# A change to a kernel

A Trainium2 kernel in raw Bass. Each change is traced through the code before it is run; then its result is given, and at the end why.

## The inputs

From the reference program:

~~~python
D_MODEL = 1024
BATCH = 1
SEQ = 1024
DEPTH = 1
DEC_BATCH = 8
DEC_SEQ = 16
PAST_LEN = 256
CHUNK = 64
QBLK = 128
H_A = 8
DH_A = 64
FOX_W = H_A * DH_A
H_B = 4
DK_B = 128
DV_B = 256
GLA_K = H_B * DK_B
GLA_V = H_B * DV_B
GLA_RANK = 16
GLA_TAU = 16
D_FF = 2816
CONV_W = 3
PLE_DIM = 256
LN_EPS = 1e-5
ALPHA = (2 * DEPTH) ** 0.25
BETA = (8 * DEPTH) ** -0.25
IN_SIZES = (FOX_W, FOX_W, FOX_W, H_A, GLA_K, GLA_K, GLA_V, GLA_V, GLA_RANK, D_MODEL, D_MODEL)
D_IN = FOX_W * 3 + H_A + GLA_K * 2 + GLA_V * 2 + GLA_RANK + D_MODEL * 2
kernel_name = "fox_gla_convffn_deepnorm_stream_step"
_drawn_inputs = setup_inputs
def setup_inputs(seed: int = 0) -> dict:
    key = jax.random.key(seed)
    ks = jax.random.split(key, 32)
    def nrm(k, shape, scale):
        return jax.random.normal(k, shape, jnp.float32) * scale
    D = D_MODEL
    return {
        "x_prompt": nrm(ks[0], (BATCH, SEQ, D), 1.0),
        "x_sample": nrm(ks[1], (DEC_BATCH, DEC_SEQ, D), 1.0),
        "cache_fox_k": nrm(ks[2], (DEPTH, DEC_BATCH, PAST_LEN, H_A, DH_A), 1.0),
        "cache_fox_v": nrm(ks[3], (DEPTH, DEC_BATCH, PAST_LEN, H_A, DH_A), 1.0),
        "cache_fox_logf": jax.nn.log_sigmoid(nrm(ks[4], (DEPTH, DEC_BATCH, PAST_LEN, H_A), 1.0) + 3.0),
        "state_gla": nrm(ks[5], (DEPTH, DEC_BATCH, H_B, DK_B, DV_B), 0.1),
        "cache_ffn_conv": nrm(ks[6], (DEPTH, DEC_BATCH, CONV_W - 1, 2 * D_FF), 1.0),
        "p_prompt": nrm(ks[7], (DEPTH, BATCH, SEQ, PLE_DIM), 1.0),
        "p_sample": nrm(ks[8], (DEPTH, DEC_BATCH, DEC_SEQ, PLE_DIM), 1.0),
        "w_in": nrm(ks[9], (DEPTH, D, D_IN), D ** -0.5),
        "b_fgate": jax.random.uniform(ks[10], (DEPTH, H_A), jnp.float32, 1.0, 4.0),
        "w_a2": nrm(ks[11], (DEPTH, GLA_RANK, GLA_K), GLA_RANK ** -0.5),
        "b_a2": nrm(ks[12], (DEPTH, GLA_K), 0.1),
        "g_gla": 1.0 + nrm(ks[13], (DEPTH, GLA_V), 0.05),
        "w_a_out": nrm(ks[14], (DEPTH, FOX_W, D), FOX_W ** -0.5),
        "w_b_out": nrm(ks[15], (DEPTH, GLA_V, D), GLA_V ** -0.5),
        "w_o": nrm(ks[16], (DEPTH, D, D), D ** -0.5 * BETA),
        "ln1_g": 1.0 + nrm(ks[17], (DEPTH, D), 0.05),
        "ln1_b": nrm(ks[18], (DEPTH, D), 0.02),
        "w_up": nrm(ks[19], (DEPTH, D, 2 * D_FF), D ** -0.5),
        "conv_w": nrm(ks[20], (DEPTH, CONV_W, 2 * D_FF), CONV_W ** -0.5),
        "conv_b": nrm(ks[21], (DEPTH, 2 * D_FF), 0.02),
        "w_down": nrm(ks[22], (DEPTH, D_FF, D), D_FF ** -0.5 * BETA),
        "ln2_g": 1.0 + nrm(ks[23], (DEPTH, D), 0.05),
        "ln2_b": nrm(ks[24], (DEPTH, D), 0.02),
        "w_pl": nrm(ks[25], (DEPTH, PLE_DIM, D), PLE_DIM ** -0.5 * BETA),
        "w_plg": nrm(ks[26], (DEPTH, D, D), D ** -0.5),
        "ln3_g": 1.0 + nrm(ks[27], (DEPTH, D), 0.05),
        "ln3_b": nrm(ks[28], (DEPTH, D), 0.02),
    }
def setup_inputs(seed=0):
    import zlib
    import numpy as np
    out = dict(_drawn_inputs(seed))
    spreads = {}
    factors = {'cache_fox_logf': 6.366,
     'state_gla': 3.613,
     'g_gla': 6.581,
     'ln1_b': 2.852,
     'conv_b': 6.448,
     'ln2_b': 2.945,
     'ln3_b': 2.741}
    for name, (base, spread) in spreads.items():
        noise = np.random.default_rng([zlib.crc32(name.encode()), seed]).standard_normal(out[name].shape)
        drawn = base * np.exp(spread * noise) if base else spread * noise
        out[name] = __import__('jax').numpy.asarray(drawn.astype(out[name].dtype))
    for name, factor in factors.items():
        out[name] = (out[name] * factor).astype(out[name].dtype)
    return out
~~~

## The kernel

This version passes the check below. Parts that the changes do not touch are left out, as marked.

~~~python
from contextlib import ExitStack
import numpy as np
# ... lines 3 to 8 stand in the diff
AX = mybir.AxisListType
P = 128
D = 1024
KT = D // P
SEQ, DEC_B, DEC_T = 1024, 8, 16
PAST = 256
T = SEQ + DEC_B * DEC_T
NP = SEQ // P
NT = T // P
THIRD = T // 3
H_A, DH = 8, 64
H_B, DK, DV = 4, 128, 256
RANK, TAU = 16, 16
D_FF, PLE = 2816, 256
NC_FF = D_FF // P
LN_EPS = 1e-5
ALPHA = 2.0 ** 0.25
NEG = -1e30
O_Q, O_K, O_V, O_F = 0, 512, 1024, 1536
# ... lines 28 to 35 stand in the diff
C_CAUSAL = C_LEV + 7 * P
C_NEG1 = C_CAUSAL + P
C_NHALF = C_NEG1 + 1
C_BM = C_NHALF + 1
C_ONE = C_BM + DEC_B
C_KEEP = C_ONE + 1
# ... lines 42 to 70 left out
def build(nc, x_prompt, x_sample, cache_fox_k, cache_fox_v, cache_fox_logf, state_gla, cache_ffn_conv,
          p_prompt, p_sample, w_in, b_fgate, w_a2, b_a2, g_gla, w_a_out, w_b_out, w_o, ln1_g, ln1_b,
          w_up, conv_w, conv_b, w_down, ln2_g, ln2_b, w_pl, w_plg, ln3_g, ln3_b, consts,
          y_p, y_s, fk_p, fv_p, fl_p, st_p, cv_p, fk_s, fv_s, fl_s, st_s, cv_s):
    ctx = ExitStack()
# ... lines 76 to 82 stand in the diff
            n = int(np.prod(dims))
            assert off + n <= M_ALL, (off, n)
            v = sb[0:parts, off:off + n]
            if len(dims) == 2:
                v = v.rearrange("p (a b) -> p a b", a=dims[0])
            if len(dims) == 3:
                v = v.rearrange("p (a b c) -> p a b c", a=dims[0], b=dims[1])
            return v
        off = {}
        def place(base, *items):
            for name, n in items:
                off[name] = base
                base += n
            return base
        e0 = place(0, ("keep", C_KEEP + 5), ("cw", 176), ("cacheT", 704), ("cols", 192), ("stat", 256))
        e0 = place(e0, ("ring", W_SLOTS * 1024), ("xT", 9216), ("oaT", 4608))
# ... lines 99 to 110 left out
        eb = place(e0, ("qb", 1152), ("kb", 1152), ("zb", 1152), ("b", 1152), ("qs", 1152), ("X", 2 * 1152),
                   ("ks", 1152), ("AT", 1152), ("vb", 2304), ("St", 768), ("S0", 2048), ("ktok", 1024),
                   ("ksm", 1024), ("qsm", 1152), ("on", 768), ("scan", 1152), ("a1T", 1152), ("wa2", 512),
# ... lines 114 to 129 stand in the diff
        causal = keep[:, C_CAUSAL:C_CAUSAL + P]
        neg1, nhalf, one = keep[:, C_NEG1:C_NEG1 + 1], keep[:, C_NHALF:C_NHALF + 1], keep[:, C_ONE:C_ONE + 1]
        bmask = keep[:, C_BM:C_BM + DEC_B]
# ... lines 133 to 139 left out
        xT = at(off["xT"], KT, T)
        ring = at(off["ring"], W_SLOTS, KT * P).rearrange("p s (k c) -> p s k c", k=KT)
        oaT = at(off["oaT"], 4, T)
# ... lines 143 to 154 left out
        cwT = at(off["cw"], 4, 44)
        cacheT = at(off["cacheT"], 44, 16)
# ... lines 157 to 174 left out
        AT = at(off["AT"], T)
# ... lines 176 to 182 left out
        wa1 = at(off["wa1"], KT, RANK)
        sq = at(off["sq"], 256)
        obT = at(off["obT"], 8, T)
# ... lines 186 to 201 stand in the diff
        def take(pe, key):
            n = len(turn)
            turn[key] = n
            if n >= 4:
                pe.wait_ge(free[n % 4], n // 4)
            return ps[:, n % 4, :]
        def filled(key):
            return full[turn[key] % 4]
        def drained(key):
            return free[turn[key] % 4]
        def count(key):
            return turn[key] // 4 + 1
        def product(eng, key):
            eng.wait_ge(filled(key), count(key))
            return ps[:, turn[key] % 4, :]
        def copied(eng, *keys):
            last = {}
            for k in keys:
                last[turn[k] % 4] = max(last.get(turn[k] % 4, 0), count(k))
            for s, v in last.items():
                eng.wait_ge(free[s], v)
        def past_pe(eng, *keys):
            last = {}
            for k in keys:
# ... lines 226 to 231 stand in the diff
        for j in range(4):
            chunks.append((("qa", j), *w_cols(w_in, O_Q + j * P)))
# ... lines 234 to 244 left out
        for j in range(KT):
            chunks.append((("ga", j), *w_cols(w_in, O_GA + j * P)))
            chunks.append((("gb", j), *w_cols(w_in, O_GB + j * P)))
            chunks.append((("ya", j), *w_cols(w_a_out, j * P, 4)))
            chunks.append((("yb", j), *w_cols(w_b_out, j * P)))
# ... lines 250 to 255 stand in the diff
        def weights(pe, name):
            n = w_index[name]
            pe.wait_ge(w_in_sem[n % W_SLOTS], 16 * (n // W_SLOTS + 1))
# ... lines 259 to 267 left out
        s_s0 = sem("state_in")
# ... lines 269 to 275 stand in the diff
        s_ok = [sem(f"k_stored{i}") for i in range(2)]
        s_ov = sem("v_stored")
# ... lines 278 to 284 stand in the diff
        s_pool = sem("pool_step")
# ... lines 286 to 307 left out
        s_mt = sem("merged_ready")
# ... lines 309 to 311 left out
        s_lrs = sem("ln_rstd_ready")
# ... lines 313 to 331 stand in the diff
            mm, tr = pe.matmul, pe.transpose
            def chain(out, pairs):
                for n, (l, r) in enumerate(pairs):
                    m = mm(out, l, r, start=(n == 0), stop=(n == len(pairs) - 1))
                return m
            def thirds(key, chunk, rhs, kt=KT, lhs=None):
                w = weights(pe, chunk) if lhs is None else lhs
                for g in range(3):
                    o = take(pe, (*key, g))
                    t = slice(g * THIRD, (g + 1) * THIRD)
                    m = chain(o[0:w.shape[-1], 0:THIRD], [(w[:, k, :], rhs[:, k, t]) for k in range(kt)])
                    m.then_inc(filled((*key, g)), 1)
                if chunk is not None:
                    w_last[chunk] = (*key, 2)
# ... lines 346 to 578 left out
            def turn_x1(n):
# ... lines 580 to 583 left out
                m.then_inc(filled(("x1T", n)), 1)
            pe.wait_ge(s_mt, 3 * KT)
            for n in range(NT):
# ... lines 587 to 590 left out
                m.then_inc(filled(("wo", n)), 1)
                if n >= 1:
# ... lines 593 to 604 stand in the diff
                for k in range(KT):
                    m = tr(o[:, k * P:(k + 1) * P], x1[:, n, k * P:(k + 1) * P], ident)
                m.then_inc(filled(("x2T", n)), 1)
                pe.wait_ge(s_pin[n % 2], 16 * (n // 2 + 1))
                o = take(pe, ("pT", n))
                for k in range(2):
                    m = tr(o[:, k * P:(k + 1) * P], pin[:, n % 2, k * P:(k + 1) * P], ident)
# ... lines 612 to 643 stand in the diff
                    embed_turn(n + 1)
                embed(n)
        @block.scalar
        def _(act):
            steps = [0]
            def link(ins):
                steps[0] += 1
                ins.then_inc(s_act, 1)
                act.wait_ge(s_act, steps[0])
            def copy(out, in_, scale=1.0):
                return act.activation(out, in_, ACT.Copy, scale=scale)
# ... lines 655 to 787 left out
            for j in range(KT):
                for g in range(3):
                    n = 3 * j + g
                    if n >= 2:
                        act.wait_ge(s_mt, n - 1)
                    for q, name in enumerate(("ga", "gb")):
                        o = product(act, (name, j, g))
# ... lines 795 to 837 stand in the diff
                    turn_in(n + 1)
                o = product(act, ("pg", n))
                if n >= 2:
                    copied(act, ("pp", n - 2))
                act.activation(sge[:, n % 2, :], o, ACT.Sigmoid).then_inc(drained(("pg", n)), 1)
        @block.vector
        def _(dve):
            steps = [0]
            def link(ins):
                steps[0] += 1
                ins.then_inc(s_dve, 1)
                dve.wait_ge(s_dve, steps[0])
            def stt(out, in0, scalar, in1, op0, op1):
                return dve.scalar_tensor_tensor(out=out, in0=in0, scalar=scalar, in1=in1, op0=op0, op1=op1)
            def rows(ap, n, w):
                return ap.rearrange("p (n w) -> p n w", w=w)[:, 0:n]
# ... lines 854 to 858 left out
            dve.tensor_copy(cwT, o[:, 0:176].rearrange("p (a c) -> p a c", a=4)).then_inc(drained("cwT"), 1)
# ... lines 860 to 886 left out
                dve.tensor_copy(kst[:, n % 2, :], o[:, 0:512]).then_inc(drained(("kt", n)), 1)
# ... lines 888 to 962 left out
            for h in range(H_B):
# ... lines 964 to 1048 left out
                for c in range(4):
                    o = product(dve, ("us", h, c))
                    for b in range(2):
                        v = S0[:, 2 * c + b, :]
                        ins = stt(v, v, dl[:, 8 + 2 * c + b:9 + 2 * c + b], o[:, b * DV:(b + 1) * DV], ALU.mult, ALU.add)
# ... lines 1054 to 1065 left out
            def stats(z):
                q = norms[0] % 4
                for c in range(2):
                    ins = dve.bn_stats(bnst[:, q, c * 6:(c + 1) * 6], z[:, c * 512:(c + 1) * 512])
# ... lines 1070 to 1072 left out
            def normed(z, out, gain, bias):
                q = (norms[0] - 1) % 4
                dve.wait_ge(s_lrs, norms[0])
# ... lines 1076 to 1081 stand in the diff
                o = product(dve, ("wo", n))
                z = x1[:, n, :]
                stt(z, xin[:, n % 2, :], ALPHA, o, ALU.mult, ALU.add).then_inc(drained(("wo", n)), 1)
# ... lines 1085 to 1134 stand in the diff
                    dve.wait_ge(s_oy[n % 3], 16 * (n // 3))
                z = z3[:, n % 3, :]
                dve.tensor_tensor(z, o, sge[:, n % 2, :], ALU.mult).then_inc(drained(("pp", n)), 1)
# ... lines 1138 to 1140 left out
                normed(z, z, g3, b3).then_inc(s_y, 1)
        @block.gpsimd
        def _(pool):
# ... lines 1144 to 1151 left out
            for n in range(NT):
                copied(pool, ("kt", n))
                dst = rows_p(fk_p)[n * P:(n + 1) * P, :] if n < NP else rows_s(fk_s)
# ... lines 1155 to 1194 left out
            for j in range(KT):
                for g in range(3):
                    n = 3 * j + g
                    copied(pool, ("ya", j, g), ("yb", j, g))
                    pool.tensor_tensor(mT[:, j, g * THIRD:(g + 1) * THIRD], sg[:, n % 2, 2, :], sg[:, n % 2, 3, :], ALU.add)\
                        .then_inc(s_mt, 1)
            norms = [0]
            def row_rstd():
                i = norms[0]
                q = i % 4
                norms[0] += 1
                pool.wait_ge(s_var, i + 1)
# ... lines 1207 to 1236 stand in the diff
                dst = y_p[0, n * P:(n + 1) * P, :] if n < NP else y_s.rearrange("b t d -> (b t) d")
# ... lines 1238 to 1245 stand in the diff
            pool.wait_ge(s_ol, 32)
        @block.sync
        def _(sp):
            def load(n):
# ... lines 1250 to 1256 stand in the diff
                sp.dma_start(dst, v.partition_broadcast(P)).then_inc(s, 16)
            sp.dma_start(keep, consts[:, 0:C_KEEP]).then_inc(s_const, 16)
            for n in range(3):
                sp.dma_start(xs[:, n, :], tokens(x_prompt[0], x_sample, n)).then_inc(s_x[n % 3], 16)
            with nc.allow_non_contiguous_dma(reason="small columns"):
                sp.dma_start(bfg, b_fgate.rearrange("o h -> h o")).then_inc(s_small, 16)
                sp.dma_start(wf, w_in[0].rearrange("(k p) n -> p k n", p=P)[:, :, O_F:O_F + H_A]).then_inc(s_small, 16)
                sp.dma_start(cvst, cache_ffn_conv[0].rearrange("b r c -> (b r) c")).then_inc(s_cv, 16)
                sp.dma_start(cwst[:, 0:3, :], conv_w[0].rearrange("j (c p) -> c j p", p=P)).then_inc(s_cv, 16)
                sp.dma_start(cwst[:, 3, :], conv_b[0].rearrange("(c p) -> c p", p=P)).then_inc(s_cv, 16)
# ... lines 1267 to 1280 left out
            for b in range(DEC_B):
                if b >= 2:
                    past_pe(sp, ("spv", b - 2))
                for dst, src in ((kp, cache_fox_k), (vp, cache_fox_v)):
                    sp.dma_start(dst[:, b % 2, :].rearrange("p (n c) -> p n c", n=2),
                                 src[0, b].rearrange("(n p) h d -> p n (h d)", p=P)).then_inc(s_kv[b % 2], 16)
            copied(sp, ("soT", DEC_B - 1), ("soT", DEC_B - 2), ("spv", DEC_B - 1))
            sp.dma_start(wa2, w_a2[0]).then_inc(s_b, 16)
            with nc.allow_non_contiguous_dma(reason="16 columns"):
                sp.dma_start(wa1, w_in[0].rearrange("(k p) n -> p k n", p=P)[:, :, O_A1:O_A1 + RANK]).then_inc(s_b, 16)
            sp.dma_start(scanm, consts[:, C_SCAN:C_ALL]).then_inc(s_b, 16)
            first_up = w_index[("uv", 0)]
            for n in range(16, first_up + 4):
                load(n)
                if n == w_index[("yb", 1)]:
# ... lines 1296 to 1323 stand in the diff
_INS = ["x_prompt", "x_sample", "cache_fox_k", "cache_fox_v", "cache_fox_logf", "state_gla", "cache_ffn_conv",
# ... lines 1325 to 1346 left out
~~~

## The check

Each version is built for the chip and then run in the instruction-level simulator with its race detector on. The run must end, and the outputs must be finite and agree with the reference within bounds. A version can fail by a data race, a semaphore race, a deadlock, NaN or inf, wrong values, a read of memory that it has not written, or a refusal by the build. The simulator fills memory that was never written with NaN and refuses most reads of bytes that still belong to an earlier tile. The race detector takes semaphore waits and drains, with what follows from them, as order. Queue order serves between TensorE's matmuls and transposes, except in the row-tile case below; on another engine it does not order a compute instruction's write after an earlier compute instruction's read, whatever the distance. It also counts as data races, when nothing orders them, two engines on one PSUM bank and 32-partition quadrant, reads included; two matmuls from different row tiles of one tiling mode into one bank and quadrant; and two Pool instructions in which different Q7 cores both read or both write the same 16 partitions, the cores being counted from each operand's start partition. A wait on an engine's compute instruction covers its earlier compute instructions. Most reads of SBUF or PSUM bytes last written under another tensor's name are refused, padding included.

## Change 1, to the kernel above

~~~diff
--- before.py
+++ after.py
@@ -3,6 +3,7 @@
 import concourse.bass as bass
 from concourse import mybir
 F32 = mybir.dt.float32
+F32R = mybir.dt.float32r
 U32 = mybir.dt.uint32
 ALU = mybir.AluOpType
 ACT = mybir.ActivationFunctionType
@@ -28,8 +29,6 @@
 O_QB, O_KB, O_VB, O_RB = 1544, 2056, 2568, 3592
 O_A1, O_GA, O_GB = 4616, 4632, 5656
 HALVES = [64, 32, 16, 8, 4, 2, 1]
-FF_GROUPS = [8, 8, 6]
-GROUP_STARTS = [sum(FF_GROUPS[:g]) for g in range(len(FF_GROUPS) + 1)]
 W_SLOTS = 4
 C_ID = 0
 C_LEV = C_ID + P
@@ -76,7 +75,8 @@
     with ctx:
         def sem(name):
             return ctx.enter_context(nc.semaphore(name))
-        M_ALL = 52900
+        M_ALL = 53200
+        SB_BASE = (nc.sbuf_base + 31) // 32 * 32
         sb = ctx.enter_context(nc.sbuf_tensor("sb", [P, M_ALL], F32))
         ps = ctx.enter_context(nc.psum_tensor("ps", [P, 4, 1024], F32))
         def at(off, *dims, parts=P):
@@ -114,16 +114,29 @@
                    ("wa1", 128), ("sq", 256))
         assert eb <= off["obT"], (eb, off["obT"])
         place(e0, ("mT", 9216), ("wo", 8192), ("sg", 4 * 384 * 2))
-        off["x1T"], off["x1"] = off["xT"], off["obT"]
-        place(off["oaT"], ("xin", 2048), ("g1", 1024), ("b1", 1024))
-        place(e0, ("hT", 9216), ("wd", 8192), ("U", 4680))
-        assert off["U"] + 4680 <= off["x1"]
-        place(off["oaT"], ("y", 2340), ("cn", 72), ("cno", 512))
-        off["plg"] = off["x1T"]
-        place(off["U"], ("g2", 1024), ("b2", 1024), ("g3", 1024), ("b3", 1024))
-        place(off["oaT"], ("pl", 2048))
-        place(off["oaT"] + 3072, ("pin", 512), ("pT", 512))
-        place(off["hT"], ("x2T", 2048), ("sge", 2048), ("z3", 3072))
+        off["x1"] = off["obT"]
+        place(off["sg"], ("xin", 2048), ("g1", 1024), ("b1", 1024))
+        assert off["b1"] + 1024 <= off["x1"]
+        off["x1h"], off["x1l"] = off["xT"], off["mT"]
+        off["hh"], off["hl"] = off["oaT"], off["oaT"] + 2304
+        ee = place(off["wo"], ("ringh", 4096), ("wdr", 2048), ("wdh", 2048), ("U", 2344), ("y", 2344), ("cn", 72),
+                   ("cno", 256))
+        assert ee <= off["x1"]
+        off["plgr"], off["plgh"] = off["x1h"], off["x1l"]
+        off["plr"], off["plh"] = off["oaT"], off["oaT"] + 2048
+        place(off["wo"], ("g2", 1024), ("b2", 1024), ("g3", 1024), ("b3", 1024), ("x2h", 2048), ("x2l", 2048),
+              ("sge", 2048), ("z3", 3072))
+        place(off["ring"], ("pin", 512), ("pTh", 512), ("pTl", 512))
+        def named(name, base, *dims, kind=F32):
+            t = nc.alloc_sbuf_tensor_at(name, [P, int(np.prod(dims))], kind, offset=SB_BASE + 4 * base)
+            v = t[:, :]
+            if len(dims) == 2:
+                v = v.rearrange("p (a b) -> p a b", a=dims[0])
+            if len(dims) == 3:
+                v = v.rearrange("p (a b c) -> p a b c", a=dims[0], b=dims[1])
+            return v
+        def rounded(name, base, *dims):
+            return named(name, base, *dims, kind=F32R)
         keep = at(off["keep"], C_KEEP)
         ident = keep[:, C_ID:C_ID + P]
         levm = keep[:, C_LEV:C_LEV + 7 * P].bitcast(U32)
@@ -186,16 +199,25 @@
         mT = at(off["mT"], KT, T)
         wo = at(off["wo"], KT, D)
         sg = at(off["sg"], 2, 4, 384)
-        x1T, x1 = at(off["x1T"], KT, T), at(off["x1"], NT, D)
+        x1 = at(off["x1"], NT, D)
+        x1h, x1l = rounded("x1_hi", off["x1h"], KT, T), rounded("x1_lo", off["x1l"], KT, T)
         xin, g1, b1 = at(off["xin"], 2, D), at(off["g1"], D), at(off["b1"], D)
-        hT, wd = at(off["hT"], 8, T), at(off["wd"], 8, D)
-        U = at(off["U"], 2, 2, 1170)
-        y = at(off["y"], 2, 1170)
-        cn, cno = at(off["cn"], 2, 2, 18), at(off["cno"], 2, 256, parts=18)
-        plg, pl = at(off["plg"], KT, D), at(off["pl"], 2, D)
+        rawu = named("up_raw", off["ring"], 2, 2, KT * P).rearrange("p e v (k c) -> p e v k c", k=KT)
+        wuh = rounded("up_hi", off["ringh"], 2, 2, KT * P).rearrange("p e v (k c) -> p e v k c", k=KT)
+        wul = rounded("up_lo", off["ring"], 2, 2, KT * P).rearrange("p e v (k c) -> p e v k c", k=KT)
+        rawd = named("down_raw", off["wdr"], 2, D)
+        wdh, wdl = rounded("down_hi", off["wdh"], 2, D), rounded("down_lo", off["wdr"], 2, D)
+        hh, hl = rounded("h_hi", off["hh"], 2, T), rounded("h_lo", off["hl"], 2, T)
+        U, y = at(off["U"], 2, 1170), named("convolved_halves", off["y"], 2, 1170)
+        cn, cno = at(off["cn"], 2, 18), at(off["cno"], 256, parts=18)
+        rplg, rpl = named("plg_raw", off["plgr"], KT, D), named("pl_raw", off["plr"], 2, D)
+        plgh, plgl = rounded("plg_hi", off["plgh"], KT, D), rounded("plg_lo", off["plgr"], KT, D)
+        plh, pll = rounded("pl_hi", off["plh"], 2, D), rounded("pl_lo", off["plr"], 2, D)
         g2, b2, g3, b3 = (at(off[n], D) for n in ("g2", "b2", "g3", "b3"))
-        pin, pT = at(off["pin"], 2, PLE), at(off["pT"], 2, 2, P)
-        x2T, sge, z3 = at(off["x2T"], 2, KT, P), at(off["sge"], 2, D), at(off["z3"], 3, D)
+        pin = at(off["pin"], 2, PLE)
+        pTh, pTl = rounded("p_hi", off["pTh"], 2, 2, P), rounded("p_lo", off["pTl"], 2, 2, P)
+        x2h, x2l = rounded("x2_hi", off["x2h"], 2, KT, P), rounded("x2_lo", off["x2l"], 2, KT, P)
+        sge, z3 = at(off["sge"], 2, D), at(off["z3"], 3, D)
         full = [sem(f"psum_full{s}") for s in range(4)]
         free = [sem(f"psum_free{s}") for s in range(4)]
         turn = {}
@@ -226,6 +248,18 @@
                 last[turn[k] % 4] = max(last.get(turn[k] % 4, 0), count(k))
             for s, v in last.items():
                 eng.wait_ge(full[s], v)
+        bank = ps.rearrange("p s (a c) -> p (s a) c", a=2)
+        up_full = [sem(f"up_full{s}") for s in range(4)]
+        up_free = [sem(f"up_free{s}") for s in range(4)]
+        dn_full = [sem(f"down_full{s}") for s in range(3)]
+        dn_free = [sem(f"down_free{s}") for s in range(3)]
+        cn_full, cn_free = sem("new_columns_full"), sem("new_columns_free")
+        def up_use(j, d, v, g):
+            n = 6 * d + 3 * v + g
+            return n % 4, 3 * j + n // 4
+        def dn_use(j, d, w):
+            n = 18 * d + w
+            return n % 3, 12 * j + n // 3
         chunks = []
         def w_cols(w, c0, kt=KT):
             return w[0].rearrange("(k p) n -> p k n", p=P)[:, :, c0:c0 + P], kt
@@ -250,6 +284,7 @@
         for c in range(NC_FF):
             chunks.append((("uv", c), *w_cols(w_up, c * P)))
             chunks.append((("ug", c), *w_cols(w_up, D_FF + c * P)))
+        UP_ROUND = sum(1 for c in chunks if c[0][0] not in ("uv", "ug")) // W_SLOTS
         w_index = {c[0]: n for n, c in enumerate(chunks)}
         w_last = {}
         w_in_sem = [sem(f"weights_in{s}") for s in range(W_SLOTS)]
@@ -269,7 +304,6 @@
         s_wo = sem("wo_in")
         s_g1 = sem("ln1_in")
         s_xin = [sem(f"x_again_in{i}") for i in range(2)]
-        s_wd = sem("wdown_in")
         s_ple = sem("embedding_weights_in")
         s_pin = [sem(f"p_in{i}") for i in range(2)]
         s_o = sem("stores_done")
@@ -278,7 +312,7 @@
         s_ol = sem("logf_stored")
         s_cols = sem("gla_columns_in")
         s_ost = sem("state_stored")
-        s_ocn = [sem(f"conv_stored{i}") for i in range(2)]
+        s_ocn = sem("conv_stored")
         s_oy = [sem(f"y_stored{i}") for i in range(3)]
         s_dve = sem("dve_step")
         s_act = sem("act_step")
@@ -313,19 +347,30 @@
         s_x1 = sem("x1_ready")
         s_u0 = sem("U_cleared")
         s_up = sem("cache_columns_ready")
-        s_ygt = sem("conv_gate_ready")
+        s_conv = sem("convolved")
+        s_cv1 = sem("convolved_tap0")
+        s_cv2 = sem("convolved_tap1")
+        s_g2 = sem("ln23_in")
         s_gel = sem("gelu_ready")
-        s_cnr = sem("conv_new_ready")
-        s_hT = sem("h_ready")
+        s_cg = sem("U_read")
+        s_hm = sem("h_ready")
+        s_hh = sem("h_hi_ready")
+        s_hl = sem("h_lo_ready")
+        s_wh = sem("up_hi_ready")
+        s_wl = sem("up_lo_ready")
+        s_dh = sem("down_hi_ready")
+        s_dl = sem("down_lo_ready")
+        s_wdi = [sem(f"down_in{i}") for i in range(2)]
+        s_xh = sem("x1_hi_ready")
+        s_xa = sem("x1_scaled")
+        s_ph = sem("plg_hi_ready")
+        s_pl = sem("plg_lo_ready")
+        s_x2h = sem("x2_hi_ready")
         s_x2 = sem("x2_ready")
         s_y = sem("y_ready")
         block = ctx.enter_context(nc.Block())
-        def store_new(eng, c):
-            copied(eng, ("cn", c))
-            src = cno[:, c % 2, :].rearrange("r (v p) -> r v p", v=2)
-            for rows_, dst in (((0, 2), cv_p[0, 0]), ((2, 18), cv_s[0].rearrange("b r c -> (b r) c"))):
-                eng.dma_start(dst.rearrange("r (v c) -> r v c", v=2)[:, :, c * P:(c + 1) * P], src[rows_[0]:rows_[1]])\
-                    .then_inc(s_ocn[c % 2], 16)
+        def split3(hi_w, lo_w, hi_x, lo_x):
+            return [(hi_w, hi_x), (hi_w, lo_x), (lo_w, hi_x)]
         UNITS = [(h, i) for h in range(H_A) for i in reversed(range(NP))]
         @block.tensor
         def _(pe):
@@ -593,12 +638,51 @@
                     turn_x1(n - 1)
             turn_x1(NT - 1)
             copied(pe, *[("x1T", n) for n in range(NT)])
-            def turn_new(c):
-                pe.wait_ge(s_cnr, c + 1)
-                o = take(pe, ("cn", c))
+            pe.wait_ge(s_xh, NT)
+            copied(pe, *[("wo", n) for n in range(NT)])
+            def up(j, d):
                 for v in range(2):
-                    m = tr(o[0:18, v * P:(v + 1) * P], cn[:, c % 2, v, :], ident)
-                m.then_inc(filled(("cn", c)), 1)
+                    pe.wait_ge(s_wl, 4 * j + 2 * d + v + 1)
+                    for g in range(3):
+                        b, n = up_use(j, d, v, g)
+                        t = slice(g * THIRD, (g + 1) * THIRD)
+                        pe.wait_ge(up_free[b], n)
+                        pairs = []
+                        for k in range(KT):
+                            pairs += split3(wuh[:, d % 2, v, k, :], wul[:, d % 2, v, k, :], x1h[:, k, t], x1l[:, k, t])
+                        chain(bank[:, b, 0:THIRD], pairs).then_inc(up_full[b], 1)
+            def new_columns(j, d):
+                pe.wait_ge(s_cg, 4 * j + 2 * d + 4)
+                pe.wait_ge(cn_free, 2 * j + d)
+                for v in range(2):
+                    m = tr(bank[0:18, 7, v * P:(v + 1) * P], cn[:, v, :], ident)
+                m.then_inc(cn_full, 1)
+            def down(j, d):
+                pe.wait_ge(s_hl, 2 * j + d + 1)
+                pe.wait_ge(s_dl, 2 * j + d + 1)
+                for w in range(2 * NT):
+                    b, n = dn_use(j, d, w)
+                    t, c = slice(w // 2 * P, (w // 2 + 1) * P), slice(w % 2 * 512, (w % 2 + 1) * 512)
+                    pe.wait_ge(dn_free[b], n)
+                    e = d % 2
+                    chain(bank[:, 4 + b, :], split3(hh[:, e, t], hl[:, e, t], wdh[:, e, c], wdl[:, e, c]))\
+                        .then_inc(dn_full[b], 1)
+            up(0, 0)
+            with pe.Fori(0, NC_FF // 2 - 1) as j:
+                for d in (1, 2):
+                    up(j, d)
+                    new_columns(j, d - 1)
+                    down(j, d - 1)
+            up(0, NC_FF - 1)
+            new_columns(0, NC_FF - 2)
+            down(0, NC_FF - 2)
+            new_columns(0, NC_FF - 1)
+            down(0, NC_FF - 1)
+            for b in range(4):
+                pe.wait_ge(up_free[b], 6 * NC_FF // 4)
+            for b in range(3):
+                pe.wait_ge(dn_free[b], 6 * NC_FF)
+            pe.wait_ge(cn_free, NC_FF)
             def embed_turn(n):
                 pe.wait_ge(s_x2, n + 1)
                 o = take(pe, ("x2T", n))
@@ -612,32 +696,17 @@
                 m.then_inc(filled(("pT", n)), 1)
             def embed(n):
                 if n == 0:
-                    pe.wait_ge(s_ple, 16 * 6)
+                    pe.wait_ge(s_pl, KT + 2)
                 copied(pe, ("x2T", n), ("pT", n))
-                for name, w, a, kt in (("pg", plg, x2T, KT), ("pp", pl, pT, 2)):
+                for name, w, a, kt in (("pg", (plgh, plgl), (x2h, x2l), KT), ("pp", (plh, pll), (pTh, pTl), 2)):
                     o = take(pe, (name, n))
                     for c in range(2):
-                        m = chain(o[:, c * 512:(c + 1) * 512],
-                                  [(a[:, n % 2, k, :], w[:, k, c * 512:(c + 1) * 512]) for k in range(kt)])
+                        cc = slice(c * 512, (c + 1) * 512)
+                        pairs = []
+                        for k in range(kt):
+                            pairs += split3(a[0][:, n % 2, k, :], a[1][:, n % 2, k, :], w[0][:, k, cc], w[1][:, k, cc])
+                        m = chain(o[:, cc], pairs)
                     m.then_inc(filled((name, n)), 1)
-            c0 = 0
-            for grp, size in enumerate(FF_GROUPS):
-                for c in range(c0, c0 + size):
-                    thirds(("uv", c), ("uv", c), x1T)
-                    thirds(("ug", c), ("ug", c), x1T)
-                    if c > c0:
-                        turn_new(c - 1)
-                turn_new(c0 + size - 1)
-                pe.wait_ge(s_hT, c0 + size)
-                pe.wait_ge(s_wd, 16 * (grp + 1))
-                last = grp == len(FF_GROUPS) - 1
-                for n in range(NT):
-                    o = take(pe, ("dn", grp, n))
-                    for c in range(2):
-                        m = chain(o[:, c * 512:(c + 1) * 512],
-                                  [(hT[:, k, n * P:(n + 1) * P], wd[:, k, c * 512:(c + 1) * 512]) for k in range(size)])
-                    m.then_inc(filled(("dn", grp, n)), 1)
-                c0 += size
             embed_turn(0)
             for n in range(NT):
                 if n + 1 < NT:
@@ -795,43 +864,67 @@
                         act.activation(sg[:, n % 2, q, :], o[:, 0:THIRD], ACT.Sigmoid).then_inc(drained((name, j, g)), 1)
             for n in range(NT):
                 o = product(act, ("x1T", n))
-                copy(x1T[:, :, n * P:(n + 1) * P], o.rearrange("p (k t) -> p k t", k=KT)).then_inc(drained(("x1T", n)), 1)
-            def new_columns(c):
-                o = product(act, ("cn", c))
-                if c >= 2:
-                    act.wait_ge(s_ocn[c % 2], 32 * (c // 2))
-                copy(cno[:, c % 2, :], o[0:18, 0:256]).then_inc(drained(("cn", c)), 1)
-            act.wait_ge(s_u0, 1)
-            for c in range(NC_FF):
-                for v, name in enumerate(("uv", "ug")):
-                    if c >= 2:
-                        act.wait_ge(s_hT, c - 1)
-                        act.wait_ge(s_cnr, c - 1)
-                    u = U[:, c % 2, v, :]
+                copy(x1h[:, :, n * P:(n + 1) * P], o.rearrange("p (k t) -> p k t", k=KT)).then_inc(s_xh, 1)
+                copy(x1[:, n, :], x1[:, n, :], ALPHA).then_inc(s_xa, 1)
+            def up_hi(j, d, v):
+                act.wait_ge(w_in_sem[2 * (d % 2) + v], 16 * UP_ROUND + 16 * j + 16 * (d // 2 + 1))
+                copy(wuh[:, d % 2, v], rawu[:, d % 2, v]).then_inc(s_wh, 1)
+            def new_columns(j, d):
+                act.wait_ge(cn_full, 2 * j + d + 1)
+                act.wait_ge(s_ocn, 64 * j + 32 * d)
+                copy(cno, bank[0:18, 7, 0:256]).then_inc(cn_free, 1)
+            def halves(j, d, first=False, more=True):
+                for v in range(2):
+                    act.wait_ge(s_cg, 4 * j + 2 * d + v + 1)
+                    u = U[:, v, :]
                     for g in range(3):
-                        o = product(act, (name, c, g))
+                        b, n = up_use(j, d, v, g)
+                        act.wait_ge(up_full[b], n + 1)
                         if g < 2:
-                            copy(u[:, 2 + g * THIRD:2 + (g + 1) * THIRD], o[:, 0:THIRD]).then_inc(drained((name, c, g)), 1)
+                            copy(u[:, 2 + g * THIRD:2 + (g + 1) * THIRD], bank[:, b, 0:THIRD]).then_inc(up_free[b], 1)
                         else:
-                            link(copy(u[:, 2 + 2 * THIRD:2 + SEQ], o[:, 0:SEQ - 2 * THIRD]))
-                            copy(u[:, 2 + SEQ:2 + SEQ + 144].rearrange("p (b t) -> p b t", t=18)[:, :, 2:18],
-                                 o[:, SEQ - 2 * THIRD:THIRD].rearrange("p (b t) -> p b t", t=16)).then_inc(drained((name, c, g)), 1)
-                if c not in GROUP_STARTS:
-                    new_columns(c - 1)
-                act.wait_ge(s_ygt, c + 1)
+                            copy(u[:, 2 + 2 * THIRD:2 + SEQ], bank[:, b, 0:SEQ - 2 * THIRD])
+                            copy(u[:, 2 + SEQ:146 + SEQ].rearrange("p (b t) -> p b t", t=18)[:, :, 2:18],
+                                 bank[:, b, SEQ - 2 * THIRD:THIRD].rearrange("p (b t) -> p b t", t=16)).then_inc(up_free[b], 1)
+                    if more:
+                        up_hi(j, d + 1, v)
+                if not first:
+                    new_columns(j, d - 1)
+                act.wait_ge(s_wdi[d % 2], 16 * j + 16 * (d // 2 + 1))
+                copy(wdh[:, d % 2, :], rawd[:, d % 2, :]).then_inc(s_dh, 1)
+                act.wait_ge(s_conv, 4 * j + 2 * d + 2)
                 act.activation(y[:, 1, 0:1168], y[:, 1, 0:1168], ACT.Gelu_apprx_tanh).then_inc(s_gel, 1)
-                if c + 1 in GROUP_STARTS:
-                    new_columns(c)
-            past_pe(act, ("dn", 2, NT - 1), ("dn", 2, NT - 2), ("dn", 2, NT - 3))
+                act.wait_ge(s_hm, 2 * j + d + 1)
+                copy(hh[:, d % 2, 0:SEQ], y[:, 0, 0:SEQ])
+                copy(hh[:, d % 2, SEQ:T].rearrange("p (b t) -> p b t", t=DEC_T),
+                     y[:, 0, SEQ + 2:SEQ + 146].rearrange("p (b t) -> p b t", t=18)[:, :, 0:DEC_T]).then_inc(s_hh, 1)
+            past_pe(act, ("wo", NT - 1))
+            for v in range(2):
+                up_hi(0, 0, v)
+            halves(0, 0, first=True)
+            with act.Fori(0, NC_FF // 2 - 1) as j:
+                for d in (1, 2):
+                    halves(j, d)
+            halves(0, NC_FF - 1, more=False)
+            new_columns(0, NC_FF - 1)
+            def ple_hi(k, w, h):
+                act.wait_ge(s_ple, 32)
+                copy(h[:, k, :], w[:, k, :]).then_inc(s_ph, 1)
+            for b in range(4):
+                act.wait_ge(up_full[b], 6 * NC_FF // 4)
+            for k in range(KT):
+                ple_hi(k, rplg, plgh)
+            for k in range(2):
+                ple_hi(k, rpl, plh)
             def turn_in(n):
                 o = product(act, ("x2T", n))
                 if n >= 2:
                     past_pe(act, ("pg", n - 2))
-                copy(x2T[:, n % 2], o.rearrange("p (k t) -> p k t", k=KT)).then_inc(drained(("x2T", n)), 1)
+                copy(x2h[:, n % 2], o.rearrange("p (k t) -> p k t", k=KT)).then_inc(s_x2h, 1)
                 o = product(act, ("pT", n))
                 if n >= 2:
                     past_pe(act, ("pp", n - 2))
-                copy(pT[:, n % 2], o[:, 0:256].rearrange("p (k t) -> p k t", k=2)).then_inc(drained(("pT", n)), 1)
+                copy(pTh[:, n % 2], o[:, 0:256].rearrange("p (k t) -> p k t", k=2)).then_inc(s_x2h, 1)
             turn_in(0)
             for n in range(NT):
                 if n + 1 < NT:
@@ -1076,6 +1169,12 @@
                 link(dve.tensor_scalar(z, z, mv[:, q, 0:1], lrs[:, q:q + 1], ALU.subtract, ALU.mult))
                 link(dve.tensor_tensor(z, z, gain, ALU.mult))
                 return dve.tensor_tensor(out, z, bias, ALU.add)
+            def x1_lo(n):
+                dve.wait_ge(s_xh, n + 1)
+                o = product(dve, ("x1T", n))
+                t = slice(n * P, (n + 1) * P)
+                dve.tensor_tensor(x1l[:, :, t], o.rearrange("p (k t) -> p k t", k=KT), x1h[:, :, t].bitcast(F32),
+                                  ALU.subtract).then_inc(drained(("x1T", n)), 1)
             dve.wait_ge(s_g1, 32)
             for n in range(NT):
                 dve.wait_ge(s_xin[n % 2], 16 * (n // 2 + 1))
@@ -1085,50 +1184,92 @@
                 copied(dve, ("wo", n))
                 stats(z)
                 normed(z, z, g1, b1).then_inc(s_x1, 1)
-            for c in range(NC_FF):
-                for v, name in enumerate(("uv", "ug")):
-                    copied(dve, *[(name, c, g) for g in range(3)])
-                    dve.wait_ge(s_up, 2 * c + v + 1)
-                    if c == 0:
-                        past_pe(dve, ("x1T", NT - 1))
-                    if c:
-                        dve.wait_ge(s_hT, c)
-                    u = U[:, c % 2, v, :]
-                    cc = v * NC_FF + c
-                    w = [cwT[:, a, cc:cc + 1] for a in range(4)]
-                    yv = y[:, v, 0:1168]
-                    link(dve.tensor_scalar(yv, u[:, 0:1168], w[0], w[3], ALU.mult, ALU.add))
-                    link(stt(yv, u[:, 1:1169], w[1], yv, ALU.mult, ALU.add))
-                    ins = stt(yv, u[:, 2:1170], w[2], yv, ALU.mult, ALU.add)
-                    if v == 0:
-                        link(ins)
-                    else:
-                        ins.then_inc(s_ygt, 1)
-                grp = [g for g in range(3) if sum(FF_GROUPS[:g]) <= c][-1]
-                k = c - sum(FF_GROUPS[:grp])
-                if k == 0 and grp:
-                    past_pe(dve, ("dn", grp - 1, NT - 1))
-                dve.wait_ge(s_gel, c + 1)
-                dve.tensor_tensor(hT[:, k, 0:SEQ], y[:, 0, 0:SEQ], y[:, 1, 0:SEQ], ALU.mult)
-                ya, yb = (rows(y[:, v, SEQ + 2:SEQ + 146], DEC_B, 18)[:, :, 0:DEC_T] for v in range(2))
-                dve.tensor_tensor(rows(hT[:, k, SEQ:T], DEC_B, DEC_T), ya, yb, ALU.mult).then_inc(s_hT, 1)
-                if k == FF_GROUPS[grp] - 1:
+                if n:
+                    x1_lo(n - 1)
+            x1_lo(NT - 1)
+            def up_lo(j, d, v):
+                dve.wait_ge(s_wh, 4 * j + 2 * d + v + 1)
+                dve.tensor_tensor(wul[:, d % 2, v], rawu[:, d % 2, v], wuh[:, d % 2, v].bitcast(F32), ALU.subtract)\
+                    .then_inc(s_wl, 1)
+            def halves(j, d, first=False, more=True):
+                c = 2 * j + d
+                if not first:
+                    dve.wait_ge(s_hl, c)
+                for v in range(2):
+                    for g in range(3):
+                        b, n = up_use(j, d, v, g)
+                        dve.wait_ge(up_free[b], n + 1)
+                    dve.wait_ge(s_up, 4 * j + 2 * d + v + 1)
+                    u, yv = U[:, v, :], y[:, v, 0:1168]
+                    w = [cwT[:, a, bass.ds(c + v * NC_FF, 1)] for a in range(4)]
+                    dve.tensor_scalar(yv, u[:, 0:1168], w[0], w[3], ALU.mult, ALU.add).then_inc(s_cv1, 1)
+                    dve.wait_ge(s_cv1, 4 * j + 2 * d + v + 1)
+                    stt(yv, u[:, 1:1169], w[1], yv, ALU.mult, ALU.add).then_inc(s_cv2, 1)
+                    dve.wait_ge(s_cv2, 4 * j + 2 * d + v + 1)
+                    stt(yv, u[:, 2:1170], w[2], yv, ALU.mult, ALU.add).then_inc(s_conv, 1)
+                    if more:
+                        up_lo(j, d + 1, v)
+                dve.wait_ge(s_dh, 2 * j + d + 1)
+                dve.tensor_tensor(wdl[:, d % 2, :], rawd[:, d % 2, :], wdh[:, d % 2, :].bitcast(F32), ALU.subtract)\
+                    .then_inc(s_dl, 1)
+                dve.wait_ge(s_gel, 2 * j + d + 1)
+                dve.tensor_tensor(y[:, 0, 0:1168], y[:, 0, 0:1168], y[:, 1, 0:1168], ALU.mult).then_inc(s_hm, 1)
+                dve.wait_ge(s_hh, 2 * j + d + 1)
+                e = d % 2
+                dve.tensor_tensor(hl[:, e, 0:SEQ], y[:, 0, 0:SEQ], hh[:, e, 0:SEQ].bitcast(F32), ALU.subtract)
+                dve.tensor_tensor(rows(hl[:, e, SEQ:T], DEC_B, DEC_T), rows(y[:, 0, SEQ + 2:SEQ + 146], DEC_B, 18)[:, :, 0:DEC_T],
+                                  rows(hh[:, e, SEQ:T].bitcast(F32), DEC_B, DEC_T), ALU.subtract).then_inc(s_hl, 1)
+            def add_down(j, d, n):
+                for w in (2 * n, 2 * n + 1):
+                    b, m = dn_use(j, d, w)
+                    dve.wait_ge(dn_full[b], m + 1)
+                    z = x1[:, n, (w % 2) * 512:(w % 2 + 1) * 512]
+                    dve.tensor_tensor(z, z, bank[:, 4 + b, :], ALU.add).then_inc(dn_free[b], 1)
+            dve.wait_ge(s_xa, NT)
+            for v in range(2):
+                up_lo(0, 0, v)
+            halves(0, 0, first=True)
+            with dve.Fori(0, NC_FF // 2 - 1) as j:
+                for d in (1, 2):
+                    halves(j, d)
                     for n in range(NT):
-                        o = product(dve, ("dn", grp, n))
-                        z = x1[:, n, :]
-                        stt(z, z, ALPHA if grp == 0 else 1.0, o, ALU.mult, ALU.add).then_inc(drained(("dn", grp, n)), 1)
-            dve.wait_ge(s_ple, 16 * 6)
+                        add_down(j, d - 1, n)
+            halves(0, NC_FF - 1, more=False)
+            for n in range(NT):
+                add_down(0, NC_FF - 2, n)
+            def ple_lo(k, i, w, h, l):
+                dve.wait_ge(s_ph, i + 1)
+                dve.tensor_tensor(l[:, k, :], w[:, k, :], h[:, k, :].bitcast(F32), ALU.subtract).then_inc(s_pl, 1)
             def second(n):
-                copied(dve, ("dn", 2, n))
                 z = x1[:, n, :]
                 stats(z)
                 normed(z, z, g2, b2).then_inc(s_x2, 1)
-                dve.wait_ge(s_x2, n + 1)
-            past_pe(dve, ("dn", 2, NT - 1))
+            def turn_lo(n):
+                dve.wait_ge(s_x2h, 2 * n + 2)
+                o = product(dve, ("x2T", n))
+                dve.tensor_tensor(x2l[:, n % 2], o.rearrange("p (k t) -> p k t", k=KT), x2h[:, n % 2].bitcast(F32),
+                                  ALU.subtract).then_inc(drained(("x2T", n)), 1)
+                o = product(dve, ("pT", n))
+                dve.tensor_tensor(pTl[:, n % 2], o[:, 0:256].rearrange("p (k t) -> p k t", k=2), pTh[:, n % 2].bitcast(F32),
+                                  ALU.subtract).then_inc(drained(("pT", n)), 1)
+            for n in range(NT):
+                add_down(0, NC_FF - 1, n)
+            dve.wait_ge(s_g2, 64)
+            for b in range(3):
+                dve.wait_ge(dn_free[b], 6 * NC_FF)
             second(0)
-            for n in range(NT):
+            for k in range(KT):
+                ple_lo(k, k, rplg, plgh, plgl)
+            for k in range(2):
+                ple_lo(k, KT + k, rpl, plh, pll)
+            second(1)
+            turn_lo(0)
+            dve.wait_ge(s_ocn, 32 * NC_FF)
+            for n in range(NT):
+                if n + 2 < NT:
+                    second(n + 2)
                 if n + 1 < NT:
-                    second(n + 1)
+                    turn_lo(n + 1)
                 copied(dve, ("pg", n))
                 o = product(dve, ("pp", n))
                 if n >= 3:
@@ -1207,30 +1348,47 @@
                 pool.tensor_scalar(lve[:, q:q + 1], mv[:, q, 1:2], LN_EPS, None, ALU.add).then_inc(s_lve, 1)
                 pool.wait_ge(s_lve, i + 1)
                 pool.tensor_tensor(lrs[:, q:q + 1], lve[:, q:q + 1], nhalf, ALU.pow).then_inc(s_lrs, 1)
-            pool.wait_ge(s_mt, 3 * KT)
-            pool.memset(U[:, :, :, 0:2], 0.0).then_inc(s_u0, 1)
             for n in range(NT):
                 row_rstd()
-            for c in range(NC_FF):
-                if c >= 2:
-                    pool.wait_ge(s_hT, c - 1)
-                    past_pe(pool, ("cn", c - 2))
-                for v in range(2):
-                    u = U[:, c % 2, v, SEQ + 2:SEQ + 146].rearrange("p (b t) -> p b t", t=18)
-                    pool.tensor_copy(u[:, :, 0:2], cacheT[:, v * NC_FF + c, :].rearrange("p (b r) -> p b r", r=2)).then_inc(s_up, 1)
-                for v in range(2):
-                    u = U[:, c % 2, v, :]
-                    copied(pool, *[(("uv", "ug")[v], c, g) for g in range(3)])
-                    pool.tensor_copy(cn[:, c % 2, v, 0:2], u[:, SEQ:SEQ + 2])
-                    ins = pool.tensor_copy(cn[:, c % 2, v, 2:18].rearrange("p (b r) -> p b r", r=2),
-                                           u[:, SEQ + 2:SEQ + 146].rearrange("p (b t) -> p b t", t=18)[:, :, 16:18])
-                ins.then_inc(s_cnr, 1)
-                if c:
-                    store_new(pool, c - 1)
-            store_new(pool, NC_FF - 1)
+            past_pe(pool, ("wo", NT - 1))
+            pool.wait_ge(s_x1, NT)
+            pool.memset(U[:, :, 0:2], 0.0).then_inc(s_cg, 2)
+            def cached(j, d, v):
+                pool.wait_ge(s_cg, 4 * j + 2 * d + v + 1)
+                u = U[:, v, SEQ + 2:SEQ + 146].rearrange("p (b t) -> p b t", t=18)
+                src = cacheT.rearrange("p c (b r) -> p c b r", r=2)[:, bass.ds(2 * j + d + v * NC_FF, 1), :, :]
+                pool.tensor_copy(u[:, :, 0:2], src.rearrange("p a b r -> p (a b) r")).then_inc(s_up, 1)
+            def gather(j, d, v):
+                if v == 0:
+                    pool.wait_ge(cn_free, 2 * j + d)
+                pool.wait_ge(s_conv, 4 * j + 2 * d + v + 1)
+                u = U[:, v, :]
+                pool.tensor_tensor(cn[:, v, 0:2], u[:, SEQ:SEQ + 2], one.to_broadcast([P, 2]), ALU.mult)
+                pool.tensor_copy(cn[:, v, 2:18].rearrange("p (b r) -> p b r", r=2),
+                                 u[:, SEQ + 2:SEQ + 146].rearrange("p (b t) -> p b t", t=18)[:, :, 16:18]).then_inc(s_cg, 1)
+            def store_new(j, d):
+                pool.wait_ge(cn_free, 2 * j + d + 1)
+                src = cno.rearrange("r (v p) -> r v p", v=2)
+                for r0, r1, dst in ((0, 2, cv_p[0, 0]), (2, 18, cv_s[0].rearrange("b r c -> (b r) c"))):
+                    pool.dma_start(dst.rearrange("r (v c) -> r v c", v=2)[:, :, bass.ds((2 * j + d) * P, P)], src[r0:r1])\
+                        .then_inc(s_ocn, 16)
+            def columns(j, d, store=True):
+                cached(j, d, 0)
+                cached(j, d, 1)
+                if store:
+                    store_new(j, d - 1)
+                gather(j, d, 0)
+                gather(j, d, 1)
+            columns(0, 0, store=False)
+            with pool.Fori(0, NC_FF // 2 - 1) as j:
+                for d in (1, 2):
+                    columns(j, d)
+            columns(0, NC_FF - 1)
+            store_new(0, NC_FF - 1)
             row_rstd()
-            for n in range(NT):
-                if n + 1 < NT:
+            row_rstd()
+            for n in range(NT):
+                if n + 2 < NT:
                     row_rstd()
                 row_rstd()
                 pool.wait_ge(s_y, n + 1)
@@ -1238,8 +1396,8 @@
                 pool.dma_start(dst, z3[:, n % 3, :]).then_inc(s_oy[n % 3], 16)
             for i in range(3):
                 pool.wait_ge(s_oy[i], 16 * 3)
+            pool.wait_ge(s_ocn, 32 * NC_FF)
             for i in range(2):
-                pool.wait_ge(s_ocn[i], 32 * NC_FF // 2)
                 pool.wait_ge(s_ok[i], 16 * (5 - i))
             pool.wait_ge(s_ost, 32 * H_B)
             pool.wait_ge(s_ov, 32)
@@ -1250,7 +1408,9 @@
                 name, src, kt = chunks[n]
                 if n >= W_SLOTS:
                     past_pe(sp, w_last[chunks[n - W_SLOTS][0]])
-                sp.dma_start(ring[:, n % W_SLOTS, 0:kt, :], src).then_inc(w_in_sem[n % W_SLOTS], 16)
+                s = n % W_SLOTS
+                slot = ring[:, s, 0:kt, :] if n < w_index[("uv", 0)] else rawu[:, s // 2, s % 2]
+                sp.dma_start(slot, src).then_inc(w_in_sem[s], 16)
             def tokens(p_, s_, n):
                 return p_[n * P:(n + 1) * P, :] if n < NP else s_.rearrange("b t d -> (b t) d")
             def bcast(v, dst, s):
@@ -1296,28 +1456,45 @@
                     sp.wait_ge(s_ost, 32 * H_B)
                     past_pe(sp, ("us", 3, 3))
                     sp.dma_start(wo, w_o[0].rearrange("(k p) n -> p k n", p=P)).then_inc(s_wo, 16)
+            sp.wait_ge(s_mt, 3 * KT)
             bcast(ln1_g[0], g1, s_g1)
             bcast(ln1_b[0], b1, s_g1)
             for n in range(NT):
                 if n >= 2:
                     copied(sp, ("wo", n - 2))
                 sp.dma_start(xin[:, n % 2, :], tokens(x_prompt[0], x_sample, n)).then_inc(s_xin[n % 2], 16)
-            c0 = 0
-            for grp, size in enumerate(FF_GROUPS):
-                past_pe(sp, ("wo", NT - 1) if grp == 0 else ("dn", grp - 1, NT - 1))
-                sp.dma_start(wd[:, 0:size, :], w_down[0].rearrange("(k p) n -> p k n", p=P)[:, c0:c0 + size, :]).then_inc(s_wd, 16)
-                for n in range(first_up + 2 * c0 + 4, min(first_up + 2 * (c0 + size) + 4, len(chunks))):
-                    load(n)
-                c0 += size
+            def load_up(j, d):
+                for v in range(2):
+                    b, n = up_use(j, d - 2, v, 2)
+                    sp.wait_ge(up_full[b], n + 1)
+                    sp.dma_start(rawu[:, d % 2, v], w_up[0].rearrange("(k p) n -> p k n", p=P)
+                                 [:, :, bass.ds((2 * j + d) * P + v * D_FF, P)]).then_inc(w_in_sem[2 * (d % 2) + v], 16)
+            def load_down(j, d, wait=True):
+                if wait:
+                    b, n = dn_use(j, d - 2, 2 * NT - 1)
+                    sp.wait_ge(dn_full[b], n + 1)
+                sp.dma_start(rawd[:, d % 2, :], w_down[0, bass.ds((2 * j + d) * P, P), :]).then_inc(s_wdi[d % 2], 16)
+            past_pe(sp, ("wo", NT - 1))
+            load_down(0, 0, wait=False)
+            load_down(0, 1, wait=False)
+            load_up(0, 2)
+            with sp.Fori(0, NC_FF // 2 - 2) as j:
+                for d in (1, 2):
+                    load_up(j, d + 2)
+                    load_down(j, d + 1)
+            load_up(0, NC_FF - 1)
+            load_down(0, NC_FF - 2)
+            load_down(0, NC_FF - 1)
+            for b in range(4):
+                sp.wait_ge(up_full[b], 6 * NC_FF // 4)
             for n in range(2):
                 sp.dma_start(pin[:, n, :], tokens(p_prompt[0, 0], p_sample[0], n)).then_inc(s_pin[n], 16)
-            past_pe(sp, ("ug", NC_FF - 1, 2))
-            sp.dma_start(plg, w_plg[0].rearrange("(k p) n -> p k n", p=P)).then_inc(s_ple, 16)
-            sp.wait_ge(s_hT, NC_FF)
-            sp.wait_ge(s_cnr, NC_FF)
-            sp.dma_start(pl, w_pl[0].rearrange("(k p) n -> p k n", p=P)).then_inc(s_ple, 16)
             for v, dst in ((ln2_g, g2), (ln2_b, b2), (ln3_g, g3), (ln3_b, b3)):
-                bcast(v[0], dst, s_ple)
+                bcast(v[0], dst, s_g2)
+            sp.dma_start(rplg, w_plg[0].rearrange("(k p) n -> p k n", p=P)).then_inc(s_ple, 16)
+            for b in range(3):
+                sp.wait_ge(dn_full[b], 6 * NC_FF)
+            sp.dma_start(rpl, w_pl[0].rearrange("(k p) n -> p k n", p=P)).then_inc(s_ple, 16)
             for n in range(2, NT):
                 past_pe(sp, ("pT", n - 2))
                 sp.dma_start(pin[:, n % 2, :], tokens(p_prompt[0, 0], p_sample[0], n)).then_inc(s_pin[n % 2], 16)
~~~

### Trace

1. Hunks in order.
- Constants: `F32R` in, `FF_GROUPS` out; `M_ALL` 52900 to 53200, plus `SB_BASE`.
- Placement: `x1h/x1l` on `xT/mT`, `hh/hl` on `oaT`, `wuh` and the down weights on `wo`, `U,y,cn,cno` on and past `sg`; `xin,g1,b1` on `sg`. Embedding buffers on the same bytes later.
- Named tensors through `alloc_sbuf_tensor_at`, several at shared addresses.
- PSUM: banks 0-3 for up, 4-6 for down, 7 for new columns, with own semaphores.
- TensorE: `up`, `new_columns`, `down` in a `Fori`; `embed` in three products.
- ScalarE: `x1h`, scaling of `x1`, `up_hi`, `halves`, `ple_hi`. VectorE: `x1_lo`, `up_lo`, `halves`, `add_down`, `turn_lo`. Pool: `cached`, `gather`, `store_new`. Sync: `load_up`, `load_down`, later loads.

2. Space. 53200*4 = 212800 bytes; 208 KiB is 212992, so 192 bytes remain for what lies under `SB_BASE`. The Trainium skill's SBUF page gives about 208 KiB usable. The printed lines do not give `nc.sbuf_base`; a small base fits. This stays a small build risk.

3. Offsets. `C_KEEP` = 1163, keep 1168, then 1344, 2048, 2240, 2496 = ring; `xT` 6592; `oaT` 15808; `e0` 20416 = `mT`; `wo` 29632; `sg` 37824. `ee` = 29632+13208 = 42840. `z3` ends at 29632+13312 = 42944. The GLA list sums to 22656, so `eb` = 43072 <= `obT` = `x1`. Hence `z3` does not reach `x1`. Start of `y`: 40168*4 is a multiple of 32. Closed.

4. Does `x1_lo(n-1)` damage `mT` still needed by `wo`? It writes token columns of n-1 in the same [KT, T] layout, after `wo(n-1)`; later `wo` products use later columns. `xT` readers ended before `s_mt` = 24. ScalarE scales `x1[n]` only after the transpose filled; VectorE waits `s_xa` 9 before the first add. Transpose slots: order wo0,wo1,x0,wo2,x1,wo3,x2; x2 takes the slot of x0, drained by `x1_lo(0)` in trip 1. No block.

5. `xin` and `g1` on `sg`: sync waits `s_mt` 24, after Pool's last read of `sg`. `U` and `y` lie on `xin,g1,b1`: Pool waits `s_x1` 9 before the memset, ScalarE waits `s_cg`, VectorE waits `s_up`. Closed.

6. Weight ring. Visible groups give 68 chunks if the elided ones are 8+24 of the projections, so `UP_ROUND` = 17 and uv0 is slot 0; the elided lines prevent direct confirmation. Chunk c waits 16*17+16*(c//2+1): chunk 0 and 1 first load, 2j+d gives j + d//2 + 1. `rawu` slot s starts at 1024*s, matching `ring`. `load_up(c)` waits `up_full` of chunk c-2 at g=2, after which `wul` and `wuh` are unread. `wul` overwrites `rawu` only after `s_wh`; TensorE waits `s_wl`. Reads of `up_lo` follow writes under that name, and `up_raw` is rewritten by DMA before ScalarE reads it.

7. Up banks. n = 6d+3v+g, bank n%4, 12 uses per j giving 3j. Loop j=0..9 covers chunks 1..20; 0 and 21 outside. Total 132/4 = 33 = `6*NC_FF//4`. Down: 18d+w, 36/3 = 12 per j, total 132 = `6*NC_FF`. Engines on each bank: TensorE and ScalarE for 0-3 and 7, TensorE and VectorE for 4-6, each turn waited. Closed.

8. `s_cg`: the memset adds 2, each gather 1. ScalarE chunk 0 waits 1 and 2; chunk 1 v0 waits 3 = gather(0,0). TensorE for chunk c waits 2c+4, which is gather(c,1). At c=21: 46 = 2+44. Is an increment of 2 on a compute instruction legal? The Trainium skill's overview says compute semaphores increment by 1; no printed check refuses 2, and every threshold counts it consistently. A residual risk, not a shown fault.

9. `cn` and `cno`. gather(c,0) waits `cn_free` c, so the transposes of c-1 were copied. ScalarE waits `s_ocn` 32c before rewriting `cno`; both DMAs of c-1 give exactly 32c, and no store of c is issued before `cn_free` c+1. So the sum cannot be met by different DMAs. Final value 704.

10. `U`. Pool writes columns 0:2 of each 18 while ScalarE writes 2:18, disjoint. Both wait the previous gather, which waited `s_conv`, so convolution reads have ended. VectorE waits all three `up_free` turns and `s_up`. Columns 0:2, 2:1026 and 1026:1170 are all written. The removed `link` between ScalarE's two copies loses nothing: disjoint outputs, and the later increment covers the earlier copy.

11. `y`. The three taps are ordered by `s_cv1`, `s_cv2`. Before rewriting, VectorE waits `s_hl` c, covering its own reads; it waited `s_hh` for ScalarE's. The decode view reads to 1152+16 = 1168, inside what was written. `hh`: ScalarE waits `s_wdi` of chunk c, whose load waited the last `dn_full` of c-2, so slot c%2 is free; `wdh` likewise, and `hl` through `s_hh`.

12. Does VectorE adding after `halves(c+1)` deadlock with TensorE? TensorE runs up(0), up(1), new(0), down(0), up(2). VectorE `halves(1)` needs up(1), ScalarE's new(0), load 2 (after up(0)), and load_down(1), unconditional: all before down(0). Middle c: `halves(c)` needs load_down(c), after down(c-2), drained after `halves(c-1)`. Sync's load_up(c+1) before load_down(c) needs only up(c-1). Tail: sync loop j=0..8 ends at up 20, down 19, then up 21, down 20, 21. ScalarE halves(21) needs cn 20, issued after up(21). Progress holds.

13. Same-engine read after write in `x1` between chunks: down(c) w=0 waits `dn_free[0]` 6c, whose last turn is w=15, covering the earlier adds; w=16 and 17 wait their own banks. VectorE's wait on `dn_full` imports that order. Before `second`, all three reach 132.

14. Embedding. `rplg` lands after all `up_full` 33; `rpl` after `dn_full` 132; both share `s_ple`, waited at 32. `plgh` on `x1l` is written after the same point; `s_pl` 10 covers both lo parts. `g2..b3` lie on `wuh`, loaded after up. `x2h/x2l` lie on down weights, written after TensorE saw `dn_free` 132. `sge` lies on `U`, `z3` on `U,y,cn,cno`, with `s_ocn` 704 waited before `z3`. `pin`, `pTh`, `pTl` on the ring follow the last up.

15. Norm order: second 0, 1, then second n+2, third n; Pool makes two, then the same pairs. Dropped wait on `s_x2`: `turn_lo(n)` waits `s_x2h` 2n+2, which follows TensorE's wait on `s_x2`, so the third norm's elided read of `x1[n]` is ordered. `x2l` reuse follows ScalarE's `past_pe` on pg and pp. Only VectorE's drain frees the slots, after ScalarE has read them.

16. Operands: `stt` and adds use one PSUM input; Pool reads only SBUF; f32r outputs are 4-byte in SBUF; each matmul uses 384 or 512 columns in one bank. Hi/lo keeps three products and drops only lo*lo, so values stay near fp32. Dynamic `bass.ds` on a pointer scalar is unusual, and the Trainium skill does not say it is refused.

17. Forecast: no race, cycle or unwritten read was found. The riskiest access is the in-place `rawu`/`wul` reuse, closed by `sp.wait_ge(up_full[b], n + 1)` with `s_wh` and `s_wl`. What remains is build risk: the small SBUF margin of step 2, the increment of 2, and dynamic operands. The version is expected to pass.

Verdict before the run: it passes the check (chance of passing: 77 in 100).

### Result

The version passed the check.

## Why change 1 passed

A near version read memory that it had not written, or went out of bounds:

~~~text
RuntimeError: Attempt to read data for sbuf tensor up_raw_51 (id: 9) accessed memory that's potentially conflicting with
  - sb (line 80, 
~~~

From that version to this one:

~~~diff
--- before.py
+++ after.py
@@ -1409,5 +1409,7 @@
                 if n >= W_SLOTS:
                     past_pe(sp, w_last[chunks[n - W_SLOTS][0]])
-                sp.dma_start(ring[:, n % W_SLOTS, 0:kt, :], src).then_inc(w_in_sem[n % W_SLOTS], 16)
+                s = n % W_SLOTS
+                slot = ring[:, s, 0:kt, :] if n < w_index[("uv", 0)] else rawu[:, s // 2, s % 2]
+                sp.dma_start(slot, src).then_inc(w_in_sem[s], 16)
             def tokens(p_, s_, n):
                 return p_[n * P:(n + 1) * P, :] if n < NP else s_.rearrange("b t d -> (b t) d")
~~~

The rule comes from the check's text and the near version's message: most reads of bytes last written under another tensor's name are refused. `up_raw` and the slots of `ring` in `sb` share addresses, both starting at `off["ring"]`. ScalarE's `up_hi` reads `rawu[:, d % 2, v]`. `load_up` serves only chunks 2 to 21. The first four feed-forward loads, `("uv", 0)` to `("ug", 1)`, go through the older `load(n)`, called for n below `first_up + 4`.

In the near version `load` wrote them all through `ring[:, n % W_SLOTS, 0:kt, :]`, thus under `sb`. The message names `up_raw_51` read over bytes that conflict with `sb`; the reader is likely ScalarE's first `up_hi` copy. The differing lines keep `ring` for `n < w_index[("uv", 0)]` and otherwise use `rawu[:, s // 2, s % 2]`. Slots 0 to 3 become (0,0), (0,1), (1,0), (1,1), the chunk parity and half that `up_hi` expects, provided `w_index[("uv", 0)]` is a multiple of 4. Addresses and semaphores stay the same. From chunk 2 on, `load_up` writes `rawu` by name, after `sp.wait_ge(up_full[b], n + 1)` has closed TensorE's reads of `wul` on those bytes.

The trace in hindsight. The forecast was right. Step 6 decided it: "`up_raw` is rewritten by DMA before ScalarE reads it". That is true, but the step never quoted the `slot = ...` line that makes it true for chunks 0 and 1, and step 17 credits `load_up`'s wait, which guards only later reuse of the bytes. Step 6's 68 chunks rested on left-out lines, as it said. The pass settles for the checker the doubts of steps 2, 8 and 16: the small SBUF space left, the increment of 2 and the `bass.ds` scalars. A chip run of them: not run.

To carry over. When a change gives an existing buffer a second tensor name, list every writer of those bytes, including older prefetch helpers that fill the first slots before the new loop starts, and check that each writes under the name that is read next.
